# A change to a kernel

A Trainium2 kernel in raw Bass. Each change is traced through the code before it is run; then its result is given, and at the end why.

## The inputs

From the reference program:

~~~python
D_MODEL = 1024
BATCH = 1
SEQ = 256
DEPTH = 1
GRID_W = 64
EPS = 1e-6
GLA_HEADS = 4
GLA_DK = 64
GLA_DV = 128
GLA_RANK = 16
GLA_NORMALIZER = 16.0
GLA_CHUNK = 64
ATT_HEADS = 8
ATT_KV_HEADS = 2
ATT_DH = 64
Q_BLOCK = 128
ROPE_THETA = 10000.0
N_EXPERTS = 32
TOP_K = 4
D_FF = D_MODEL
SWIGLU_ALPHA = 1.702
SWIGLU_LIMIT = 7.0
EXPERT_BLOCK = 256
GLA_QK = GLA_HEADS * GLA_DK
GLA_V = GLA_HEADS * GLA_DV
ATT_Q = ATT_HEADS * ATT_DH
ATT_KV = ATT_KV_HEADS * ATT_DH
D_MIX = GLA_V + ATT_Q
IN_SPLITS = (GLA_QK, GLA_QK, GLA_V, GLA_V, GLA_RANK, GLA_RANK, ATT_Q, ATT_KV, ATT_KV)
D_IN = GLA_QK * 2 + GLA_V * 2 + GLA_RANK * 2 + ATT_Q + ATT_KV * 2
kernel_name = "hybrid_gla_axialgqa_moe_encoder"
_drawn_inputs = setup_inputs
def setup_inputs(seed: int = 0) -> dict:
    key = jax.random.key(seed)
    ks = jax.random.split(key, 20)
    f32 = jnp.float32
    L = DEPTH
    def nrm(k, shape, scale):
        return jax.random.normal(k, shape, f32) * scale
    def gain(k, shape):
        return 1.0 + 0.05 * jax.random.normal(k, shape, f32)
    return {
        "x": nrm(ks[0], (BATCH, SEQ, D_MODEL), 1.0),
        "mix_norm_g": gain(ks[1], (L, D_MODEL)),
        "w_in": nrm(ks[2], (L, D_MODEL, D_IN), D_MODEL ** -0.5),
        "w_gate_f": nrm(ks[3], (L, GLA_RANK, GLA_QK), GLA_RANK ** -0.5),
        "b_gate_f": nrm(ks[4], (L, GLA_QK), 0.1),
        "w_gate_b": nrm(ks[5], (L, GLA_RANK, GLA_QK), GLA_RANK ** -0.5),
        "b_gate_b": nrm(ks[6], (L, GLA_QK), 0.1),
        "gla_head_g": gain(ks[7], (L, GLA_DV)),
        "q_norm_g": gain(ks[8], (L, ATT_DH)),
        "k_norm_g": gain(ks[9], (L, ATT_DH)),
        "w_out": nrm(ks[10], (L, D_MIX, D_MODEL), D_MIX ** -0.5),
        "ffn_norm_g": gain(ks[11], (L, D_MODEL)),
        "w_router": nrm(ks[12], (L, D_MODEL, N_EXPERTS), D_MODEL ** -0.5),
        "b_router": nrm(ks[13], (L, N_EXPERTS), 0.01),
        "w1": nrm(ks[14], (L, N_EXPERTS, D_MODEL, 2 * D_FF), D_MODEL ** -0.5),
        "b1": nrm(ks[15], (L, N_EXPERTS, 2 * D_FF), 0.02),
        "w2": nrm(ks[16], (L, N_EXPERTS, D_FF, D_MODEL), D_FF ** -0.5),
        "b2": nrm(ks[17], (L, N_EXPERTS, D_MODEL), 0.02),
        "final_norm_g": gain(ks[18], (D_MODEL,)),
    }
def setup_inputs(seed=0):
    import zlib
    import numpy as np
    out = dict(_drawn_inputs(seed))
    spreads = {}
    factors = {'q_norm_g': 4.03, 'k_norm_g': 3.393, 'b1': 5.42, 'b2': 6.244}
    for name, (base, spread) in spreads.items():
        noise = np.random.default_rng([zlib.crc32(name.encode()), seed]).standard_normal(out[name].shape)
        drawn = base * np.exp(spread * noise) if base else spread * noise
        out[name] = __import__('jax').numpy.asarray(drawn.astype(out[name].dtype))
    for name, factor in factors.items():
        out[name] = (out[name] * factor).astype(out[name].dtype)
    return out
~~~

## The kernel

This version passes the check below. Parts that the changes do not touch are left out, as marked.

~~~python
from contextlib import ExitStack
import numpy as np
import concourse.bass as bass
from concourse import mybir
F32 = mybir.dt.float32
I32 = mybir.dt.int32
U32 = mybir.dt.uint32
BF16 = mybir.dt.bfloat16
ALU = mybir.AluOpType
ACT = mybir.ActivationFunctionType
AX = mybir.AxisListType
P = 128
SEQ = 256
TILES = SEQ // P
D = 1024
KD = D // P
EPS = 1e-6
GRID_W = 64
GLA_HEADS, DK, DV, RANK, CHUNK = 4, 64, 128, 16, 64
GLA_NORMALIZER = 16.0
CHUNKS = SEQ // CHUNK
HEADS, KV_HEADS, DH = 8, 2, 64
ROPE_THETA = 10000.0
EXPERTS, TOP_K, FF = 32, 4, 1024
PARTS = 3
ALPHA, LIMIT = 1.702, 7.0
# ... lines 27 to 36 left out
CAP = 64
GROUPS = P // CAP
ROUNDS = SEQ // CAP
FG = FF // GROUPS
SUB = FG // P
SLOTS = 8
SLOT = 4096
B_ROWS = PARTS * EXPERTS
CONSTS = 4
LATE = 2
SENTINEL = 3e38
WORK = 14080
# ... lines 49 to 56 stand in the diff
W2_CHUNKS = FF // (W2_ROWS * P)
PER_EXPERT = W1_CHUNKS + W2_CHUNKS
# ... lines 59 to 71 stand in the diff
    p = np.arange(P)
    ident = np.eye(P)
    slots = np.tile(np.arange(1, CAP + 1), (P, GROUPS))
# ... lines 75 to 78 left out
    before = as_bf16_pairs(p[:, None] < p[None, :])
# ... lines 80 to 93 left out
def encoder_layer(nc, x, w_in, w_out, w_router, w1, b1, w2, b2, gate_w, columns, rows, final_g,
                  c_keep, c_front, later, split, out):
    ctx = ExitStack()
    with ctx:
        def sb(name, shape, dt=F32):
            return ctx.enter_context(nc.sbuf_tensor(name, shape, dt))[tuple(slice(None) for _ in shape)]
        def sem(name):
            return ctx.enter_context(nc.semaphore(name))
        ring = sb("ring", [P, SLOTS * SLOT])
# ... lines 103 to 105 left out
        ident, slots = ckeep[:, 0:P], ckeep[:, P:2 * P]
# ... lines 107 to 109 left out
        biases = sb("biases", [P, D])
# ... lines 111 to 114 left out
        gated = wr_sb.rearrange("p k e -> p (k e)").rearrange("p (t c) -> p t c", c=P)
# ... lines 116 to 120 left out
        work = sb("work", [P, WORK])
        class Carve:
            def __init__(self, base, start=0):
                self.base, self.at = base, start
            def __call__(self, *shape):
                n = int(np.prod(shape))
                piece = self.base[:, self.at:self.at + n]
                self.at += n
                if len(shape) == 2:
                    piece = piece.rearrange("p (a b) -> p a b", b=shape[1])
                elif len(shape) == 3:
                    piece = piece.rearrange("p (a b c) -> p a b c", b=shape[1], c=shape[2])
                return piece
# ... lines 134 to 175 left out
        scratch = Carve(ring, 5 * SLOT)
        gA, gM, gB, gX = (scratch(4, SEQ) for _ in range(4))
        decayed = Carve(ring, KD * D_IN)
# ... lines 179 to 185 stand in the diff
        at_split = KD * SEQ + (OUTSIDE - 1) * SLOT
        early_rows = [tok.rearrange("p t d -> p (t d)"), work[:, at_split:at_split + SLOT // W1_ROWS]]
        back = Carve(work)
        chosen = back(TILES * EXPERTS // 2).bitcast(BF16).rearrange("p (t e) -> p t e", e=EXPERTS)
        weight = back(TILES, EXPERTS)
        rank_t = back(TILES, TABLE)
        gate_t = back(TILES, TABLE)
        onehot = back(TILES, CAP)
        gatedT = back(TILES, P)
        xg = back(KD * CAP)
        res = back(D // GROUPS)
        assert back.at <= KD * SEQ
        back = Carve(work, at_split + SLOT // W1_ROWS)
        at_glu = back.at
        glu = back(FG)
        lin = back(FG)
        rows_sb = glu
        part_sb = back(TILES, P)
        gateT = part_sb.rearrange("p t c -> p (t c)")
# ... lines 205 to 215 stand in the diff
            gv_sb gr_sb gr_sig swish_done sg_done qkT_ps qkT_sb
            score_ps nmax_done prob_done prob_normed probT_ps probT_a probT_v attT_ps attT_sb att_used
            backward_ps mix_ps mix_a mix_done ogla_ps ogla_sq ogla_var ogla_rstd ogla_sb
            glaT_ps glaT_v glaT_a h_ps h_done hsq var2 rstd2 hT_ps hT_v hT_a
# ... lines 220 to 232 stand in the diff
        MIX = (2, 5)
# ... lines 234 to 246 stand in the diff
        def row_of(chunk, r, width):
            return chunk[r] if isinstance(chunk, list) else chunk[:, r * width:(r + 1) * width]
        @block.sync
        def _(sp):
            sp.dma_start(h[:, 0, :], x[0:P, :]).then_inc(S.x0_in, 16)
            sp.dma_start(h[:, 1, :], x[P:SEQ, :]).then_inc(S.x1_in, 16)
            for k in range(KD):
                sp.dma_start(w_in_sb[:, k, :], w_in[k * P:(k + 1) * P, :]).then_inc(win_in[k], 16)
# ... lines 255 to 265 left out
            for u in range(W1_RUN):
                for r in range(W1_RUN):
                    sp.dma_start(ffn_pairs[u * P // W1_RUN:(u + 1) * P // W1_RUN, r:KD:W1_RUN],
                                 columns[r:P:W1_RUN, KD + u:2 * KD:W1_RUN],
                                 allow_slow_non_contiguous=True).then_inc(S.pairs_in, 16)
            for kv in range(KV_HEADS):
                sp.dma_start(w_out_att[kv * DH:(kv + 1) * DH, :, :],
                             w_out[GLA_V + kv * 4 * DH:GLA_V + (kv + 1) * 4 * DH, :].rearrange("(b p) n -> p b n", p=DH))\
                    .then_inc(S.w_out_att_in, 16)
            sp.dma_start(w_out_gla, w_out[0:GLA_V, :].rearrange("(k p) n -> p k n", p=P)).then_inc(S.w_out_gla_in, 16)
            def rows_of(e, r):
                if r < W1_CHUNKS:
                    return w1[e].rearrange("(c p r) n -> c p (r n)", p=P, r=W1_RUN)[r // PAIR]
# ... lines 279 to 289 stand in the diff
            def load_early(i):
                load(early[i], early_in[i], EARLY[i] // PER_EXPERT, EARLY[i] % PER_EXPERT)
            def load_split(i):
                e, r = divmod(EARLY[i], PER_EXPERT)
                assert r < W1_CHUNKS
                n = SLOT // W1_ROWS
                for j in range(W1_ROWS):
                    at = r % PAIR * SLOT + j * n
# ... lines 298 to 305 left out
            sp.wait_ge(S.ogla_ps, 1)
            for i in range(OUTSIDE - 1):
                load_early(i)
            sp.wait_ge(S.att_used, 1)
            first_ring(6)
            sp.wait_ge(S.glaT_ps, TILES)
            load_split(OUTSIDE - 1)
            sp.wait_ge(S.h_ps, 2 * TILES)
# ... lines 314 to 348 stand in the diff
                    sp.dma_start(out[0:P, 0:512], tok[:, 0, 0:512]).then_inc(S.stored, 16)
                sp.wait_ge(S.fin_v, t + 1)
                sp.dma_start(out[t * P:(t + 1) * P, 512:D], tok[:, t, 512:D]).then_inc(S.stored, 16)
            sp.wait_ge(S.stored, 16 * 2 * TILES)
        @block.gpsimd
        def _(pool):
# ... lines 355 to 372 left out
            pool.wait_ge(S.const_in, 16 * CONSTS)
            pool.wait_ge(S.swish_done, TILES)
            sg8 = sg.rearrange("p t (h d) -> p (t h) d", d=DV)
            pool.tensor_tensor(sg8, sg8, head_g.rearrange("p (o d) -> p o d", o=1).broadcast_to([P, TILES * GLA_HEADS, DV]),
                               ALU.mult).then_inc(S.sg_done, 1)
            pool.wait_ge(S.ogla_var, 1)
            rsqrt(stat[:, 56:64], stat[:, 48:56], 8).then_inc(S.ogla_rstd, 1)
# ... lines 380 to 385 stand in the diff
        @block.scalar
        def _(act):
            act.dma_start(col, columns).then_inc(S.col_in, 16)
            act.wait_ge(S.x0_in, 16)
            nc.scalar.activation(rot.rearrange("p a b -> p (a b)")[:, 0:D], h[:, 0, :], ACT.Square,
                                 accum_out=stat[:, 0:1]).then_inc(S.sq_done, 1)
            act.wait_ge(S.col_in, 16)
            for k in (2, 3, 6, 7):
                act.wait_ge(S.xT_ps, k // 2 + 1)
                nc.scalar.activation(turned[:, k, :], bank[7][:, (k % 2) * SEQ:(k % 2 + 1) * SEQ], ACT.Copy,
                                     scale=mix_g[:, k:k + 1]).then_inc(S.xT_a, 1)
# ... lines 397 to 399 left out
            def query_out(t):
                nc.scalar.activation(raw[:, t, 0:ATT_Q].rearrange("p (b k d) -> p k b d", k=KV_HEADS, d=DH),
                                     bank[3 + t][:, :].rearrange("p (k b d) -> p k b d", k=KV_HEADS, d=DH), ACT.Copy,
                                     scale=stat[:, 4 + t:5 + t]).then_inc(S.raw_sb, 1)
            act.wait_ge(S.pass1, 2)
            query_out(0)
            for t in range(TILES):
                inv = stat[:, 4 + t:5 + t]
                nc.scalar.activation(raw[:, t, ATT_Q:QK], bank[0][:, t * SEQ:t * SEQ + ATT_KV], ACT.Copy,
                                     scale=inv).then_inc(S.raw_sb, 1)
                nc.scalar.activation(av[:, t, :], bank[0][:, t * SEQ + ATT_KV:(t + 1) * SEQ], ACT.Copy,
                                     scale=inv).then_inc(S.raw_sb, 1)
# ... lines 412 to 505 left out
            act.wait_ge(S.gathered, 1)
            nc.scalar.activation(rows_sb[:, SEQ:2 * SEQ], bank[6][:, 0:SEQ], ACT.Copy).then_inc(S.rows_done, 1)
            def rows_out(n):
# ... lines 509 to 514 stand in the diff
                rows_out(n + 1)
                act.wait_ge(S.hidT_ps, n + 1)
                nc.scalar.activation(hidT, bank[5][:, :].rearrange("p (s q) -> p s q", q=P), ACT.Copy)\
                    .then_inc(S.hidT_sb, 1)
                act.wait_ge(S.gatedT_ps, n + 1)
                nc.scalar.activation(gatedT, bank[7][:, 0:SEQ].rearrange("p (t q) -> p t q", q=P), ACT.Copy)\
# ... lines 521 to 548 stand in the diff
                                     accum_out=stat[:, 8 + i:9 + i]).then_inc(S.ysq, 1)
            act.wait_ge(S.combined, rounds * (TILES * EXPERTS) + (TILES * (EXPERTS - 1) + 1))
            square_y(0)
            square_y(1)
            act.wait_ge(S.combined, rounds * (TILES * EXPERTS) + (TILES * (EXPERTS - 1) + 2))
# ... lines 554 to 562 left out
        def _(dve):
# ... lines 564 to 590 left out
            def part_of(i, n=1):
                rows_ = slice(i * EXPERTS, (i + n) * EXPERTS)
                return nc.vector.tensor_copy(b1_parts[rows_, :], b1_wide[rows_, :])
            def rest_of(i):
                rows_ = slice(i * EXPERTS, (i + 1) * EXPERTS)
# ... lines 596 to 798 left out
            def bias_select(n):
                nc.vector.tensor_scalar(sel, slots[0:B_ROWS, 0:CAP], 0.0, pick[0:B_ROWS, bass.ds(n, 1)], ALU.mult, ALU.add)\
                    .then_inc(S.sel_ready, 1)
# ... lines 802 to 856 left out
            def later_rounds():
# ... lines 858 to 864 left out
                for r in range(1, ROUNDS):
                    last = nc.vector.tensor_scalar(stat[0:1, 12 + r:13 + r], stat[0:1, 12:13], CAP * r + 0.5, None, ALU.is_gt)
                step(last)
                step(nc.vector.tensor_reduce(stat[0:1, 16:17], stat[0:1, 13:12 + ROUNDS], AX.X, ALU.add))
                nc.vector.tensor_copy(extra[0:1, 0:1], stat[0:1, 16:17]).then_inc(S.extra_done, 1)
            def gather_mask(n):
                for t in range(TILES):
# ... lines 872 to 881 stand in the diff
                dve.wait_ge(S.half_gathered, 1)
                nc.vector.tensor_copy(rows_sb[:, 0:SEQ], bank[3][:, 0:SEQ]).then_inc(S.half_rows, 1)
            def half_out(half, b):
                n = KD // 2
                runs = W1_RUN // GROUPS
                dve.wait_ge((S.half_turned, S.turned_ps)[half], 1)
                nc.vector.tensor_tensor(xg[:, half * n * CAP:(half + 1) * n * CAP].rearrange("p (j r c) -> p j r c", j=GROUPS, c=CAP),
# ... lines 889 to 900 stand in the diff
                nc.vector.tensor_scalar(glu, bank[2][:, :], LIMIT, None, ALU.min).then_inc(S.glu_ready, 1)
                nc.vector.tensor_scalar(lin, bank[5][:, :], LIMIT, -LIMIT, ALU.min, ALU.max).then_inc(S.dve_step, 1)
                dve.wait_ge(S.dve_step, n * 2 + (base + 1))
                nc.vector.scalar_tensor_tensor(lin, lin, 1.0, glu, ALU.add, ALU.mult).then_inc(S.dve_step, 1)
# ... lines 905 to 911 stand in the diff
            half_rows_out()
# ... lines 913 to 915 left out
            later_rounds()
# ... lines 917 to 948 stand in the diff
            def mean_y(t):
                nc.vector.tensor_tensor(stat[:, t:t + 1], stat[:, 8 + 2 * t:9 + 2 * t], stat[:, 9 + 2 * t:10 + 2 * t], ALU.add)\
                    .then_inc(S.ysum, 1)
                dve.wait_ge(S.ysum, t + 1)
                mean_eps(stat[:, 2 + t:3 + t], stat[:, t:t + 1], D).then_inc(S.var3, 1)
            def scaled(t):
# ... lines 955 to 961 stand in the diff
            dve.wait_ge(S.ysq, 2)
# ... lines 963 to 970 left out
        def _(pe):
            mm = nc.tensor.matmul
# ... lines 973 to 1223 left out
            def of_group(columns_, g, j):
                n = W2_RUN // GROUPS
                return columns_[:, g * FF:(g + 1) * FF].rearrange("p (m r) -> p m r", r=W2_RUN)[:, :, j * n:(j + 1) * n]
            def start_hidden(n):
                pe.wait_ge(S.sel_ready, n + 1)
                for g in range(2):
                    for j in range(GROUPS):
                        mm(bank[(2, 5)[g]][j * CAP:(j + 1) * CAP, :], sel, of_group(b1_parts, g, j),
                           start=True, stop=False, skip_group_check=True)
# ... lines 1233 to 1258 left out
            def add_row(i):
                t, nb = divmod(i, 2)
# ... lines 1261 to 1265 left out
            RUNS = W1_RUN // GROUPS
# ... lines 1267 to 1275 left out
            def turn_first(half):
                pe.wait_ge((S.half_rows, S.rows_done)[half], 1)
                apart = rows_sb[:, half * RUNS * P:(half + 1) * RUNS * P].rearrange("p (m r) -> p m r", r=RUNS)
# ... lines 1279 to 1281 left out
            def gather(n):
                pe.wait_ge(S.onehot_ready, n + 1)
                pe.wait_ge(S.xg_ready, n)
                if not isinstance(n, int) or n >= 2:
                    pe.wait_ge(S.res_ready, n - 1)
                for t in range(TILES):
                    for j in range(GROUPS):
# ... lines 1289 to 1312 stand in the diff
                    if c in EARLY:
                        i = EARLY.index(c)
                        pe.wait_ge(early_in[i], 16 if i < OUTSIDE - 1 else 16 * W1_ROWS)
                        return early[i] if i < OUTSIDE - 1 else early_rows
                    s = ring_slot(c)
# ... lines 1318 to 1364 stand in the diff
                    start_hidden(n)
                    pe.wait_ge(S.xg_ready, n + 1)
# ... lines 1367 to 1444 stand in the diff
    from concourse.bass_utils import run_bass_kernel_spmd
# ... lines 1446 to 1451 left out
    rows = np.concatenate([np.asarray(v).reshape(-1) for v in (q_norm_g, k_norm_g, gla_head_g, b_router)])
# ... lines 1453 to 1482 left out
~~~

## The check

Each version is built for the chip and then run in the instruction-level simulator with its race detector on. The run must end, and the outputs must be finite and agree with the reference within bounds. A version can fail by a data race, a semaphore race, a deadlock, NaN or inf, wrong values, a read of memory that it has not written, or a refusal by the build. The simulator fills memory that was never written with NaN and refuses most reads of bytes that still belong to an earlier tile.

## Change 1, to the kernel above

~~~diff
--- before.py
+++ after.py
@@ -49,8 +49,7 @@
 EARLY = (19, 31, 49)
 OUTSIDE = len(EARLY)
 TURN = 1
-PAIRS_FROM = 72
-FINE = (3, 4, 5)
+PAIRS_FROM = 50
 W1_ROWS = SLOT // (2 * FF)
 W2_ROWS = SLOT // D
 W1_CHUNKS = KD // W1_ROWS
@@ -59,13 +58,22 @@
 UNROLL = 4
 PER_BODY = UNROLL * PER_EXPERT
 PAIR = 2
-WRITTEN = 4
-BIAS_AT, RESIDUAL_AT = 13, 15
+LAST_TWO = 2
+WRITTEN = 10
+BIAS_AT, RESIDUAL_AT, GAIN_AT = 6, 7, 9
 W1_RUN = PAIR * W1_ROWS
 W2_RUN = PAIR * W2_ROWS
-assert W2_RUN * P == FF and (PAIRS_FROM - OUTSIDE + TURN) % PAIR == 0 and PAIRS_FROM % SLOTS == 0
+assert W2_RUN * P == FF and (PAIRS_FROM - OUTSIDE + TURN) % PAIR == 0
+assert max(EARLY) < PAIRS_FROM <= WRITTEN * PER_EXPERT - SLOTS and PAIRS_FROM % PAIR == 0
+assert BIAS_AT < GAIN_AT < WRITTEN and EARLY[0] < GAIN_AT * PER_EXPERT
 assert PER_BODY % SLOTS == 0 and EXPERTS % UNROLL == 0 and W2_CHUNKS == GROUPS and W2_ROWS == SUB
 LOADS_PER_BODY = PER_BODY // SLOTS
+BODIES = EXPERTS // UNROLL
+HEAD = WRITTEN % UNROLL
+assert (EXPERTS - LAST_TWO - WRITTEN) % UNROLL == 0 and HEAD == LAST_TWO
+LAST_CHUNKS = [(EXPERTS - 2, r) for r in range(W1_CHUNKS)] + [(EXPERTS - 1, r) for r in range(W1_CHUNKS)] \
+    + [(e, W1_CHUNKS + s) for e in (EXPERTS - 2, EXPERTS - 1) for s in range(W2_CHUNKS)]
+FINE_FROM = 2 * W1_CHUNKS
 TABLE = ROUNDS * EXPERTS + UNROLL
 ATT_PAIRS = HEADS // KV_HEADS
 def shape_constants():
@@ -179,7 +187,6 @@
         kk = decayed(4, 7, CHUNK)
         assert decayed.at <= 5 * SLOT
         w_in_sb = ring[:, 0:KD * D_IN].rearrange("p (k n) -> p k n", n=D_IN)
-        fin_g = ring[:, 0:D]
         w_out_att = ring[:, 6 * SLOT:7 * SLOT].rearrange("p (k n) -> p k n", n=D)
         w_out_gla = ring[:, 7 * SLOT:8 * SLOT].rearrange("p (k n) -> p k n", n=D)
         early = [work[:, KD * SEQ + i * SLOT:KD * SEQ + (i + 1) * SLOT] for i in range(OUTSIDE - 1)]
@@ -205,11 +212,21 @@
         hidT = back(SUB, P)
         left = Carve(work, at_split)(TILES, D)
         assert back.at <= WORK
+        end = Carve(work, KD * SEQ)
+        fin_g = end(D)
+        one_row = end(P)[B_ROWS:B_ROWS + 1, :]
+        gain_row = biases[B_ROWS:B_ROWS + 1, :]
+        xg_last = end(KD * CAP)
+        hidT_last = end(SUB, P)
+        gatedT_last = end(TILES, P)
+        res_last = end(D // GROUPS)
+        sig_last = end(FG)
+        assert end.at <= KD * SEQ + SLOT
         b1_wide = tok.rearrange("p t d -> p (t d)")
         hT = [turned[:, :, 0:P], Carve(work, at_glu)(KD, P)]
         ffn_pairs = sb("ffn_pairs", [P, KD])
         bank = [ctx.enter_context(nc.psum_tensor(f"bank{i}", [P, 512], F32))[:, :] for i in range(8)]
-        names = """x0_in x1_in ident_done col_in const_in late_in w_out_att_in w_out_gla_in fin_g_in b1_in b2_in pairs_in stored
+        names = """x0_in x1_in ident_done col_in const_in late_in w_out_att_in w_out_gla_in gain_in b1_in b2_in pairs_in stored
             sq_done var_done rstd_done xT_ps xT_v xT_a diag_done rms_ps rms_sb pass1 pass2 pass3
             zg_tok zgT_ps zg_sb gqk_sb raw_sb raw_sq hvar_done hrstd_done rope_done wr_done
             gates_ps gates_sb gabs gln arg_done exp_done gla_ready kk_done
@@ -220,13 +237,15 @@
             parts_ps part_sb_done logit_ps top_done wexp_done chosen_done rank_ps count_ps tables_done gateT_ps gateT_sb extra_done
             onehot_ready onehot_first half_gathered half_rows half_turned half_xg gathered rows_done turned_ps xg_ready glu_ready sig_ready hid_ready combined
             gated_ready gatedT_ps gatedT_sb hidT_ps hidT_sb res_ready chunk_used
+            one_done gain_ps gain_sb lin_out lin_swished
             y_gained ysq ysum var3 fin_a fin_v
             dve_step pool_step b1_split marks sel_ready""".split()
         S = type("Semaphores", (), {n: sem(n) for n in names})
         win_in = [sem(f"win_in{k}") for k in range(KD)]
         slot_in = [sem(f"slot_in{s}") for s in range(SLOTS)]
         pair_in = [sem(f"pair_in{s}") for s in range(SLOTS // PAIR)]
-        piece_in = [sem(f"piece_in{i}") for i in range(GROUPS * len(FINE))]
+        piece_in = win_in
+        assert len(piece_in) == GROUPS * (len(LAST_CHUNKS) - FINE_FROM)
         early_in = [sem(f"early_in{s}") for s in range(OUTSIDE)]
         Y = (0, 1, 3, 4)
         PAIR_BANKS = ((0, 1), (3, 4))
@@ -234,13 +253,17 @@
         VALUES, BACKWARD = 6, 7
         PARTS_BANK = (6, 0)
         block = ctx.enter_context(nc.Block())
-        ring_chunks = [c for c in range(WRITTEN * PER_BODY) if c not in EARLY]
+        ring_chunks = [c for c in range(WRITTEN * PER_EXPERT) if c not in EARLY]
         def slot_of(c):
             return (c - OUTSIDE + TURN) % SLOTS
         def ring_slot(c):
             return (ring_chunks.index(c) + TURN) % SLOTS
         def slot(s):
             return ring[:, s * SLOT:(s + 1) * SLOT]
+        def singles(s):
+            return (PAIRS_FROM - 1 - OUTSIDE - (s - TURN) % SLOTS) // SLOTS + 1
+        def last_slot(j):
+            return slot_of(HEAD * PER_EXPERT + j)
         def halves(tile, i):
             n = W2_ROWS // GROUPS
             return tile.rearrange("p (m r) -> p m r", r=W2_ROWS)[:, :, i * n:(i + 1) * n]
@@ -279,11 +302,12 @@
                 return w2[e].rearrange("(p r) n -> p (r n)", r=W2_RUN)
             def load(to, loaded, e, r):
                 sp.dma_start(to, rows_of(e, r)[:, r % PAIR * SLOT:(r % PAIR + 1) * SLOT]).then_inc(loaded, 16)
-            def load_pieces(to, e, r):
+            def load_pieces(j, to, e, r):
                 for i in range(GROUPS):
                     n = SLOT // GROUPS
                     at = r % PAIR * SLOT + i * n
-                    sp.dma_start(to[:, i * n:(i + 1) * n], rows_of(e, r)[:, at:at + n]).then_inc(piece_in[FINE.index(r) * GROUPS + i], 16)
+                    sp.dma_start(to[:, i * n:(i + 1) * n], rows_of(e, r)[:, at:at + n])\
+                        .then_inc(piece_in[(j - FINE_FROM) * GROUPS + i], 16)
             def first_ring(s):
                 c = (s - TURN) % SLOTS
                 load(slot(s), slot_in[s], c // PER_EXPERT, c % PER_EXPERT)
@@ -314,35 +338,37 @@
             first_ring(7)
             def load_pair(s, e, r):
                 sp.dma_start(ring[:, s * SLOT:(s + PAIR) * SLOT], rows_of(e, r)).then_inc(pair_in[s // PAIR], 16)
+            bias_used = BIAS_AT * PER_EXPERT + PER_EXPERT
+            gain_sent = False
             for i in range(SLOTS, len(ring_chunks)):
                 c, s = ring_chunks[i], ring_slot(ring_chunks[i])
+                if not gain_sent and ring_chunks[i - SLOTS] + 1 >= bias_used:
+                    sp.wait_ge(S.chunk_used, bias_used)
+                    sp.dma_start(gain_row, final_g).then_inc(S.gain_in, 16)
+                    gain_sent = True
                 if c < PAIRS_FROM:
                     sp.wait_ge(S.chunk_used, ring_chunks[i - SLOTS] + 1)
                     load(slot(s), slot_in[s], c // PER_EXPERT, c % PER_EXPERT)
                 elif c % PAIR == 0:
-                    sp.wait_ge(S.chunk_used, ring_chunks[i - SLOTS] + PAIR)
+                    sp.wait_ge(S.chunk_used, ring_chunks[i - SLOTS + PAIR - 1] + 1)
                     load_pair(s, c // PER_EXPERT, c % PER_EXPERT)
+            assert gain_sent
             sp.wait_ge(S.extra_done, 1)
             rounds = sp.value_load(extra[0:1, 0:1], min_val=0, max_val=ROUNDS - 1)
-            bodies = EXPERTS // UNROLL
-            last = rounds * bodies + (bodies - 1)
-            with sp.Fori(WRITTEN, last) as it:
-                for u in range(0, PER_BODY, PAIR):
+            last = rounds * BODIES + (BODIES - 1)
+            with sp.Fori(WRITTEN // UNROLL, last) as it:
+                for u in range(HEAD * PER_EXPERT, HEAD * PER_EXPERT + PER_BODY, PAIR):
                     q, r = divmod(u, PER_EXPERT)
                     s = slot_of(u)
                     sp.wait_ge(S.chunk_used, it * PER_BODY + (u - SLOTS + PAIR))
                     load_pair(s, (it * UNROLL + q) % EXPERTS, r)
-            for u in range(PER_BODY):
-                q, r = divmod(u, PER_EXPERT)
-                sp.wait_ge(S.chunk_used, last * PER_BODY + (u - SLOTS + 1))
-                if q == UNROLL - 1 and r in FINE:
-                    load_pieces(slot(slot_of(u)), EXPERTS - 1, r)
+            for j, (e, r) in enumerate(LAST_CHUNKS):
+                s = last_slot(j)
+                sp.wait_ge(S.chunk_used, last * PER_BODY + (HEAD * PER_EXPERT + j - SLOTS + 1))
+                if j < FINE_FROM:
+                    load(slot(s), slot_in[s], e, r)
                 else:
-                    load(slot(slot_of(u)), slot_in[slot_of(u)], EXPERTS - UNROLL + q, r)
-            final_first = (EXPERTS - 1) * PER_EXPERT
-            assert slot_of(final_first) == 0
-            sp.wait_ge(S.chunk_used, last * PER_BODY + (final_first % PER_BODY + 1))
-            sp.dma_start(fin_g, final_g.broadcast_to([P, D])).then_inc(S.fin_g_in, 16)
+                    load_pieces(j, slot(s), e, r)
             for t in range(TILES):
                 if t == 0:
                     sp.wait_ge(S.fin_a, 1)
@@ -380,6 +406,8 @@
             for t in range(TILES):
                 pool.wait_ge(S.var2, t + 1)
                 rsqrt(stat[:, 4 + t:5 + t], stat[:, 2 + t:3 + t], 1).then_inc(S.rstd2, 1)
+            pool.wait_ge(S.chunk_used, EARLY[0] + 1)
+            pool.memset(one_row, 1.0).then_inc(S.one_done, 1)
             for t in range(TILES):
                 pool.wait_ge(S.var3, t + 1)
                 rsqrt(stat[:, 4 + t:5 + t], stat[:, 2 + t:3 + t], 1).then_inc(S.rstd2, 1)
@@ -509,6 +537,10 @@
                 act.wait_ge(S.gathered, n + 1)
                 act.wait_ge(S.hid_ready, n)
                 nc.scalar.activation(rows_sb, bank[6][:, :], ACT.Copy).then_inc(S.rows_done, 1)
+            def spread_gain():
+                for nb in range(2):
+                    act.wait_ge(S.gain_ps, nb + 1)
+                    nc.scalar.activation(fin_g[:, nb * 512:(nb + 1) * 512], bank[7][:, :], ACT.Copy).then_inc(S.gain_sb, 1)
             def expert(n):
                 act.wait_ge(S.glu_ready, n + 1)
                 nc.scalar.activation(bank[2][:, :], glu, ACT.Sigmoid, scale=ALPHA).then_inc(S.sig_ready, 1)
@@ -521,28 +553,37 @@
                     .then_inc(S.gatedT_sb, 1)
                 act.wait_ge(S.chunk_used, (n + 1) * PER_EXPERT)
                 nc.scalar.activation(res, bank[6][:, :], ACT.Copy).then_inc(S.res_ready, 1)
-            for n in range(UNROLL):
+            for n in range(WRITTEN):
+                if n == GAIN_AT:
+                    spread_gain()
                 expert(n)
-            bodies = EXPERTS // UNROLL
             act.wait_ge(S.extra_done, 1)
             rounds = act.value_load(extra[0:1, 0:1], min_val=0, max_val=ROUNDS - 1)
-            with act.Fori(1, rounds * bodies + (bodies - 1)) as it:
-                for q in range(UNROLL):
+            with act.Fori(WRITTEN // UNROLL, rounds * BODIES + (BODIES - 1)) as it:
+                for q in range(HEAD, HEAD + UNROLL):
                     expert(it * UNROLL + q)
-            final = rounds * EXPERTS + (EXPERTS - 1)
-            for q in range(UNROLL - 1):
-                expert(rounds * EXPERTS + (EXPERTS - UNROLL + q))
-            for i in range(GROUPS):
-                act.wait_ge(S.glu_ready, final + (i + 1))
-                nc.scalar.activation(halves(bank[2][:, :], i), halves(glu, i), ACT.Sigmoid, scale=ALPHA).then_inc(S.sig_ready, 1)
-                act.wait_ge(S.hidT_ps, final + (i + 1))
-                nc.scalar.activation(hidT[:, 2 * i:2 * i + 2, :], bank[(6, 2)[i]][:, 0:SEQ].rearrange("p (r q) -> p r q", q=P), ACT.Copy)\
-                    .then_inc(S.hidT_sb, 1)
-            act.wait_ge(S.gatedT_ps, final + 1)
-            nc.scalar.activation(gatedT, bank[7][:, 0:SEQ].rearrange("p (t q) -> p t q", q=P), ACT.Copy)\
-                .then_inc(S.gatedT_sb, 1)
-            act.wait_ge(S.chunk_used, (final + 1) * PER_EXPERT)
+            n = rounds * EXPERTS + (EXPERTS - 2)
+            def swish(n):
+                act.wait_ge(S.glu_ready, n + 1)
+                nc.scalar.activation(sig_last, glu, ACT.Sigmoid, scale=ALPHA).then_inc(S.sig_ready, 1)
+            def gates_out(n, to):
+                act.wait_ge(S.gatedT_ps, n + 1)
+                nc.scalar.activation(to, bank[7][:, 0:SEQ].rearrange("p (t q) -> p t q", q=P), ACT.Copy).then_inc(S.gatedT_sb, 1)
+            def hidden_out(n, to, b):
+                act.wait_ge(S.hidT_ps, n + 1)
+                nc.scalar.activation(to, bank[b][:, :].rearrange("p (s q) -> p s q", q=P), ACT.Copy).then_inc(S.hidT_sb, 1)
+            rows_out(n + 1)
+            gates_out(n, gatedT_last)
+            swish(n)
+            hidden_out(n, hidT, 7)
+            act.wait_ge(S.hid_ready, n + 1)
+            swish(n + 1)
+            gates_out(n + 1, gatedT)
+            hidden_out(n + 1, hidT_last, 5)
+            act.wait_ge(S.chunk_used, n * PER_EXPERT + (FINE_FROM + W2_CHUNKS))
             nc.scalar.activation(res, bank[6][:, :], ACT.Copy).then_inc(S.res_ready, 1)
+            act.wait_ge(S.chunk_used, n * PER_EXPERT + len(LAST_CHUNKS))
+            nc.scalar.activation(res_last[:, 0:256], bank[2][:, 0:256], ACT.Copy).then_inc(S.res_ready, 1)
             def square_y(i):
                 t, nb = divmod(i, 2)
                 nc.scalar.activation(left[:, t, nb * 512:(nb + 1) * 512], bank[Y[i]][:, :], ACT.Square,
@@ -872,10 +913,10 @@
                     last = nc.vector.tensor_scalar(onehot[:, t, :], slots[:, 0:CAP], rank_t[:, t, bass.ds(n, 1)],
                                                    stat[:, 4 + t:5 + t], ALU.is_equal, ALU.mult)
                 last.then_inc(S.onehot_ready, 1)
-            def gathered_out(n):
+            def gathered_out(n, to, b):
                 dve.wait_ge(S.turned_ps, n + 1)
-                nc.vector.tensor_tensor(xg.rearrange("p (h r c) -> p h r c", h=GROUPS, c=CAP),
-                                        bank[2][:, :].rearrange("p (r h c) -> p h r c", h=GROUPS, c=CAP),
+                nc.vector.tensor_tensor(to.rearrange("p (h r c) -> p h r c", h=GROUPS, c=CAP),
+                                        bank[b][:, :].rearrange("p (r h c) -> p h r c", h=GROUPS, c=CAP),
                                         ffn_pairs.rearrange("p (h r o) -> p h r o", h=GROUPS, o=1).broadcast_to([P, GROUPS, W1_RUN, CAP]),
                                         ALU.mult).then_inc(S.xg_ready, 1)
             def half_rows_out():
@@ -889,12 +930,14 @@
                                         bank[b][:, SEQ:2 * SEQ].rearrange("p (r j c) -> p j r c", j=GROUPS, c=CAP),
                                         ffn_pairs[:, half * n:(half + 1) * n].rearrange("p (j r o) -> p j r o", j=GROUPS, o=1)
                                         .broadcast_to([P, GROUPS, runs, CAP]), ALU.mult).then_inc((S.half_xg, S.xg_ready)[half], 1)
-            def expert(n):
+            def gated_out(n):
                 dve.wait_ge(S.gatedT_ps, n)
                 for t in range(TILES):
                     last = nc.vector.tensor_scalar(gated[:, t, :], slots, rank_t[:, t, bass.ds(n, 1)],
                                                    gate_t[:, t, bass.ds(n, 1)], ALU.is_equal, ALU.mult)
                 last.then_inc(S.gated_ready, 1)
+            def expert(n):
+                gated_out(n)
                 dve.wait_ge(S.gathered, n + 1)
                 gather_mask(n + 1)
                 dve.wait_ge(S.chunk_used, n * PER_EXPERT + W1_CHUNKS)
@@ -905,7 +948,7 @@
                 dve.wait_ge(S.dve_step, n * 2 + (base + 2))
                 dve.wait_ge(S.sig_ready, n + 1)
                 nc.vector.tensor_tensor(lin, lin, bank[2][:, :], ALU.mult).then_inc(S.hid_ready, 1)
-                gathered_out(n + 1)
+                gathered_out(n + 1, xg, 2)
                 bias_select(n + 1)
             first_mask(0)
             first_mask(1)
@@ -917,32 +960,34 @@
             dve.wait_ge(S.gateT_ps, 1)
             nc.vector.tensor_copy(gateT[B_ROWS:P, :], bank[7][B_ROWS:P, 0:SEQ]).then_inc(S.gateT_sb, 1)
             base = steps[0]
-            for n in range(UNROLL):
+            for n in range(WRITTEN):
                 expert(n)
-            bodies = EXPERTS // UNROLL
             dve.wait_ge(S.extra_done, 1)
             rounds = dve.value_load(extra[0:1, 0:1], min_val=0, max_val=ROUNDS - 1)
-            with dve.Fori(1, rounds * bodies + (bodies - 1)) as it:
-                for q in range(UNROLL):
+            with dve.Fori(WRITTEN // UNROLL, rounds * BODIES + (BODIES - 1)) as it:
+                for q in range(HEAD, HEAD + UNROLL):
                     expert(it * UNROLL + q)
-            final = rounds * EXPERTS + (EXPERTS - 1)
-            for q in range(UNROLL - 1):
-                expert(rounds * EXPERTS + (EXPERTS - UNROLL + q))
-            dve.wait_ge(S.gatedT_ps, final)
-            for t in range(TILES):
-                last = nc.vector.tensor_scalar(gated[:, t, :], slots, rank_t[:, t, bass.ds(final, 1)],
-                                               gate_t[:, t, bass.ds(final, 1)], ALU.is_equal, ALU.mult)
-            last.then_inc(S.gated_ready, 1)
-            dve.wait_ge(S.chunk_used, final * PER_EXPERT + W1_CHUNKS)
-            for i in range(GROUPS):
-                lin_i = halves(lin, i)
-                nc.vector.tensor_scalar(halves(glu, i), halves(bank[2][:, :], i), LIMIT, None, ALU.min).then_inc(S.glu_ready, 1)
-                nc.vector.tensor_scalar(lin_i, halves(bank[5][:, :], i), LIMIT, -LIMIT, ALU.min, ALU.max).then_inc(S.dve_step, 1)
-                dve.wait_ge(S.dve_step, final * 2 + (base + 2 * i + 1))
-                nc.vector.scalar_tensor_tensor(lin_i, lin_i, 1.0, halves(glu, i), ALU.add, ALU.mult).then_inc(S.dve_step, 1)
-                dve.wait_ge(S.dve_step, final * 2 + (base + 2 * i + 2))
-                dve.wait_ge(S.sig_ready, final + (i + 1))
-                nc.vector.tensor_tensor(lin_i, lin_i, halves(bank[2][:, :], i), ALU.mult).then_inc(S.hid_ready, 1)
+            n = rounds * EXPERTS + (EXPERTS - 2)
+            def swiglu(n, turn, w1_done):
+                dve.wait_ge(S.chunk_used, w1_done)
+                nc.vector.tensor_scalar(glu, bank[2][:, :], LIMIT, None, ALU.min).then_inc(S.glu_ready, 1)
+                nc.vector.tensor_scalar(lin, bank[5][:, :], LIMIT, -LIMIT, ALU.min, ALU.max).then_inc(S.lin_out, 1)
+                dve.wait_ge(S.lin_out, turn)
+                nc.vector.scalar_tensor_tensor(lin, lin, 1.0, glu, ALU.add, ALU.mult).then_inc(S.lin_swished, 1)
+                dve.wait_ge(S.lin_swished, turn)
+                dve.wait_ge(S.sig_ready, n + 1)
+                nc.vector.tensor_tensor(lin, lin, sig_last, ALU.mult).then_inc(S.hid_ready, 1)
+            gated_out(n)
+            dve.wait_ge(S.gathered, n + 1)
+            gather_mask(n + 1)
+            gated_out(n + 1)
+            gathered_out(n + 1, xg_last, 7)
+            bias_select(n + 1)
+            swiglu(n, 1, n * PER_EXPERT + W1_CHUNKS)
+            dve.wait_ge(S.hidT_ps, n + 1)
+            swiglu(n + 1, 2, n * PER_EXPERT + FINE_FROM)
+            dve.wait_ge(S.chunk_used, n * PER_EXPERT + len(LAST_CHUNKS))
+            nc.vector.tensor_copy(res_last[:, 256:512], bank[2][:, 256:512]).then_inc(S.res_ready, 1)
             def gained(t, nb):
                 cols = slice(nb * 512, (nb + 1) * 512)
                 nc.vector.tensor_tensor(tok[:, t, cols], bank[Y[2 * t + nb]][:, :], fin_g[:, cols], ALU.mult).then_inc(S.y_gained, 1)
@@ -955,7 +1000,7 @@
                 dve.wait_ge(S.rstd2, TILES + t + 1)
                 nc.vector.scalar_tensor_tensor(tok[:, t, 512:D], bank[Y[2 * t + 1]][:, :], stat[:, 4 + t:5 + t], fin_g[:, 512:D],
                                                ALU.mult, ALU.mult).then_inc(S.fin_v, 1)
-            dve.wait_ge(S.fin_g_in, 16)
+            dve.wait_ge(S.gain_sb, 2)
             dve.wait_ge(S.combined, rounds * (TILES * EXPERTS) + (TILES * (EXPERTS - 1) + 1))
             dve.wait_ge(S.ysq, 1)
             gained(0, 0)
@@ -1289,24 +1334,32 @@
                         last = mm(bank[6][j * CAP:(j + 1) * CAP, :], onehot[:, t, :], h[:, t, j * 512:(j + 1) * 512],
                                   start=t == 0, stop=t == TILES - 1, skip_group_check=True)
                 last.then_inc(S.gathered, 1)
-            def turn_rows(n):
+            def turn_rows(n, b):
                 pe.wait_ge(S.rows_done, n + 1)
                 apart = rows_sb.rearrange("p (m r) -> p m r", r=W1_RUN)
                 for r in range(W1_RUN):
-                    last = nc.tensor.transpose(bank[2][:, r * P:(r + 1) * P], apart[:, :, r], ident)
+                    last = nc.tensor.transpose(bank[b][:, r * P:(r + 1) * P], apart[:, :, r], ident)
                 last.then_inc(S.turned_ps, 1)
+            def spread_gain(c):
+                if c % 2 == 0:
+                    pe.wait_ge(S.gatedT_sb, GAIN_AT)
+                    pe.wait_ge(S.one_done, 1)
+                    pe.wait_ge(S.gain_in, 16)
+                    if c > 0:
+                        pe.wait_ge(S.gain_sb, c // 2)
+                    mm(bank[7][:, :], one_row, gain_row[:, c * 256:(c + 2) * 256], start=True, stop=True).then_inc(S.gain_ps, 1)
             def add_h(i):
                 t, nb = divmod(i, 2)
                 mm(bank[Y[i]][:, :], ident, h[:, t, nb * 512:(nb + 1) * 512], start=False, stop=False, skip_group_check=True)
-            def combine(i, start=False, stop=False):
+            def combine(i, start=False, stop=False, columns_=gatedT, rows_=res):
                 t, j = divmod(i, 2)
-                last = mm(bank[Y[i]][:, :], gatedT[j * CAP:(j + 1) * CAP, t, :], res[j * CAP:(j + 1) * CAP, :],
+                last = mm(bank[Y[i]][:, :], columns_[j * CAP:(j + 1) * CAP, t, :], rows_[j * CAP:(j + 1) * CAP, :],
                           start=start, stop=stop, skip_group_check=True)
                 if j == 1:
                     last.then_inc(S.combined, 1)
-            def nth_in_body(u):
-                return u // SLOTS + 1
-            def loaded(q, r, it, final_body):
+            def nth_pair(u):
+                return (u - PAIRS_FROM) // SLOTS + 1
+            def loaded(q, r, it):
                 u = q * PER_EXPERT + r
                 if isinstance(it, int):
                     c = it * PER_BODY + u
@@ -1318,47 +1371,40 @@
                     if c < PAIRS_FROM:
                         pe.wait_ge(slot_in[s], (ring_chunks.index(c) // SLOTS + 1) * 16)
                     elif r % PAIR == 0:
-                        pe.wait_ge(pair_in[s // PAIR], ((c - PAIRS_FROM) // SLOTS + 1) * 16)
+                        pe.wait_ge(pair_in[s // PAIR], nth_pair(c) * 16)
                     return slot(s)
                 s = slot_of(u)
-                if final_body:
-                    singles = (PAIRS_FROM - 1 - OUTSIDE - (s - TURN) % SLOTS) // SLOTS + 1
-                    pe.wait_ge(slot_in[s], (singles + nth_in_body(u)) * 16)
-                elif r % PAIR == 0:
-                    pe.wait_ge(pair_in[s // PAIR], (it * LOADS_PER_BODY + (nth_in_body(u) - PAIRS_FROM // SLOTS)) * 16)
+                if r % PAIR == 0:
+                    pe.wait_ge(pair_in[s // PAIR], (it * LOADS_PER_BODY + nth_pair(u)) * 16)
                 return slot(s)
-            def slot_for(q, r):
-                return slot(slot_of(q * PER_EXPERT + r))
-            def last_hidden(n, q):
-                def turn(i):
-                    pe.wait_ge(S.hid_ready, n + (i + 1))
-                    apart = lin.rearrange("p (m r) -> p m r", r=W2_ROWS)
-                    for r in range(2):
-                        last = nc.tensor.transpose(bank[(6, 2)[i]][:, r * P:(r + 1) * P], apart[:, :, 2 * i + r], ident)
-                    last.then_inc(S.hidT_ps, 1)
-                def second_layer(s, r):
-                    chunk = slot_for(q, W1_CHUNKS + s)
+            def first_layer(chunk, c, x):
+                for r in range(W1_ROWS):
+                    k = c * W1_ROWS + r
                     for j in range(GROUPS):
-                        last = mm(bank[6][j * CAP:(j + 1) * CAP, :], hidT[:, r, s * CAP:(s + 1) * CAP],
+                        for g in range(2):
+                            last = mm(bank[(2, 5)[g]][j * CAP:(j + 1) * CAP, :], x[:, k * CAP:(k + 1) * CAP],
+                                      of_group(row_of(chunk, r, 2 * FF), g, j), start=False, stop=k == KD - 1,
+                                      skip_group_check=True)
+                return last
+            def second_layer(chunk, s, rows_, b, hidden):
+                for r in rows_:
+                    for j in range(GROUPS):
+                        last = mm(bank[b][j * CAP:(j + 1) * CAP, :], hidden[:, r, s * CAP:(s + 1) * CAP],
                                   row_of(chunk, r, D)[:, j * 512:(j + 1) * 512], start=s == 0 and r == 0,
                                   stop=s == W2_CHUNKS - 1 and r == W2_ROWS - 1, skip_group_check=True)
-                    return last
+                return last
+            def turn_hidden(n, b):
+                pe.wait_ge(S.hid_ready, n + 1)
+                apart = lin.rearrange("p (m r) -> p m r", r=W2_ROWS)
+                for r in range(W2_ROWS):
+                    last = nc.tensor.transpose(bank[b][:, r * P:(r + 1) * P], apart[:, :, r], ident)
+                last.then_inc(S.hidT_ps, 1)
+            def turn_gated(n):
                 pe.wait_ge(S.gated_ready, n + 1)
-                pe.wait_ge(S.gatedT_sb, n)
                 for t in range(TILES):
                     last = nc.tensor.transpose(bank[7][:, t * P:(t + 1) * P], gated[:, t, :], ident)
                 last.then_inc(S.gatedT_ps, 1)
-                turn(0)
-                for s in range(W2_CHUNKS):
-                    for r in range(W2_ROWS):
-                        if r % 2 == 0:
-                            pe.wait_ge(piece_in[FINE.index(W1_CHUNKS + s) * GROUPS + r // 2], 16)
-                            pe.wait_ge(S.hidT_sb, n + (1 if s == 0 and r == 0 else 2))
-                        if s == 0 and r == 1:
-                            turn(1)
-                        last = second_layer(s, r)
-                    last.then_inc(S.chunk_used, 1)
-            def expert(n, q, it, first=False, second=False, rows=None, final=False, final_body=False):
+            def expert(n, q, it, first=False, second=False, rows=None):
                 if first:
                     pe.wait_ge(S.half_xg, 1)
                 else:
@@ -1367,78 +1413,97 @@
                 for c in range(W1_CHUNKS):
                     if first and c == W1_CHUNKS // 2:
                         pe.wait_ge(S.xg_ready, 1)
-                    fine = final and c in FINE
-                    chunk = slot_for(q, c) if fine else loaded(q, c, it, final_body)
-                    for r in range(W1_ROWS):
-                        k = c * W1_ROWS + r
-                        if fine:
-                            pe.wait_ge(piece_in[FINE.index(c) * GROUPS + r], 16)
-                        for j in range(GROUPS):
-                            for g in range(2):
-                                last = mm(bank[(2, 5)[g]][j * CAP:(j + 1) * CAP, :], xg[:, k * CAP:(k + 1) * CAP],
-                                          of_group(row_of(chunk, r, 2 * FF), g, j), start=False, stop=k == KD - 1,
-                                          skip_group_check=True)
-                    last.then_inc(S.chunk_used, 1)
+                    first_layer(loaded(q, c, it), c, xg).then_inc(S.chunk_used, 1)
                     if first and c == 0:
                         turn_first(1)
                     if first and c == 1:
                         turn_gates()
                     if rows:
                         rows(c)
-                if not final:
-                    gather(n + 1)
+                gather(n + 1)
                 if not first:
                     pe.wait_ge(S.res_ready, n)
                     if second:
                         pe.wait_ge(S.extra_done, 1)
                     for i in range(4):
                         combine(i, start=second)
-                if final:
-                    last_hidden(n, q)
-                    return
-                pe.wait_ge(S.hid_ready, n + 1)
-                apart = lin.rearrange("p (m r) -> p m r", r=W2_ROWS)
-                for r in range(W2_ROWS):
-                    last = nc.tensor.transpose(bank[5][:, r * P:(r + 1) * P], apart[:, :, r], ident)
-                last.then_inc(S.hidT_ps, 1)
-                pe.wait_ge(S.gated_ready, n + 1)
+                turn_hidden(n, 5)
                 if first:
                     pe.wait_ge(S.gateT_sb, 1)
                 else:
                     pe.wait_ge(S.gatedT_sb, n)
-                for t in range(TILES):
-                    last = nc.tensor.transpose(bank[7][:, t * P:(t + 1) * P], gated[:, t, :], ident)
-                last.then_inc(S.gatedT_ps, 1)
-                turn_rows(n + 1)
+                if rows == spread_gain:
+                    pe.wait_ge(S.gain_sb, 2)
+                turn_gated(n)
+                turn_rows(n + 1, 2)
                 pe.wait_ge(S.hidT_sb, n + 1)
                 for s in range(W2_CHUNKS):
-                    chunk = loaded(q, W1_CHUNKS + s, it, final_body)
-                    for r in range(W2_ROWS):
-                        for j in range(GROUPS):
-                            last = mm(bank[6][j * CAP:(j + 1) * CAP, :], hidT[:, r, s * CAP:(s + 1) * CAP],
-                                      row_of(chunk, r, D)[:, j * 512:(j + 1) * 512], start=s == 0 and r == 0,
-                                      stop=s == W2_CHUNKS - 1 and r == W2_ROWS - 1, skip_group_check=True)
-                    last.then_inc(S.chunk_used, 1)
+                    second_layer(loaded(q, W1_CHUNKS + s, it), s, range(W2_ROWS), 6, hidT).then_inc(S.chunk_used, 1)
+            def last_two(n):
+                def one_chunk(j, x):
+                    s = last_slot(j)
+                    pe.wait_ge(slot_in[s], (singles(s) + 1) * 16)
+                    first_layer(slot(s), j % W1_CHUNKS, x).then_inc(S.chunk_used, 1)
+                def one_piece(j, i, b, hidden):
+                    pe.wait_ge(piece_in[(j - FINE_FROM) * GROUPS + i], 32)
+                    rows_ = range(i * W2_ROWS // GROUPS, (i + 1) * W2_ROWS // GROUPS)
+                    last = second_layer(slot(last_slot(j)), j % W2_CHUNKS, rows_, b, hidden)
+                    if i == GROUPS - 1:
+                        last.then_inc(S.chunk_used, 1)
+                start_hidden(n)
+                pe.wait_ge(S.xg_ready, n + 1)
+                one_chunk(0, xg)
+                gather(n + 1)
+                one_chunk(1, xg)
+                pe.wait_ge(S.gatedT_sb, n)
+                turn_gated(n)
+                one_chunk(2, xg)
+                pe.wait_ge(S.gatedT_sb, n + 1)
+                turn_rows(n + 1, 7)
+                one_chunk(3, xg)
+                pe.wait_ge(S.res_ready, n)
+                for i in range(4):
+                    combine(i)
+                pe.wait_ge(S.lin_out, 1)
+                start_hidden(n + 1)
+                pe.wait_ge(S.xg_ready, n + 2)
+                one_chunk(4, xg_last)
+                turn_hidden(n, 7)
+                for j in range(5, FINE_FROM):
+                    one_chunk(j, xg_last)
+                pe.wait_ge(S.hidT_sb, n + 1)
+                one_piece(8, 0, 6, hidT)
+                one_piece(8, 1, 6, hidT)
+                turn_gated(n + 1)
+                one_piece(9, 0, 6, hidT)
+                turn_hidden(n + 1, 5)
+                one_piece(9, 1, 6, hidT)
+                pe.wait_ge(S.hidT_sb, n + 2)
+                one_piece(10, 0, 2, hidT_last)
+                pe.wait_ge(S.res_ready, n + 1)
+                for i in range(4):
+                    combine(i, columns_=gatedT_last)
+                one_piece(10, 1, 2, hidT_last)
+                one_piece(11, 0, 2, hidT_last)
+                one_piece(11, 1, 2, hidT_last)
+                pe.wait_ge(S.gatedT_sb, n + 2)
+                pe.wait_ge(S.res_ready, n + 3)
+                for i in range(4):
+                    combine(i, stop=True, rows_=res_last)
             first_gather(0, 0)
             first_gather(0, 1)
             first_gather(1, 0)
             turn_first(0)
             first_gather(1, 1)
-            for n in range(WRITTEN * UNROLL):
+            for n in range(WRITTEN):
                 expert(n, n % UNROLL, n // UNROLL, first=n == 0, second=n == 1,
-                       rows=add_row if n == BIAS_AT else add_h if n == RESIDUAL_AT else None)
-            bodies = EXPERTS // UNROLL
+                       rows={BIAS_AT: add_row, RESIDUAL_AT: add_h, GAIN_AT: spread_gain}.get(n))
             pe.wait_ge(S.extra_done, 1)
             rounds = pe.value_load(extra[0:1, 0:1], min_val=0, max_val=ROUNDS - 1)
-            with pe.Fori(WRITTEN, rounds * bodies + (bodies - 1)) as it:
-                for q in range(UNROLL):
+            with pe.Fori(WRITTEN // UNROLL, rounds * BODIES + (BODIES - 1)) as it:
+                for q in range(HEAD, HEAD + UNROLL):
                     expert(it * UNROLL + q, q, it)
-            for q in range(UNROLL):
-                expert(rounds * EXPERTS + (EXPERTS - UNROLL + q), q, rounds * bodies + (bodies - 1),
-                       final=q == UNROLL - 1, final_body=True)
-            pe.wait_ge(S.res_ready, rounds * EXPERTS + EXPERTS)
-            for i in range(4):
-                combine(i, stop=True)
+            last_two(rounds * EXPERTS + (EXPERTS - 2))
 def kernel(x, mix_norm_g, w_in, w_gate_f, b_gate_f, w_gate_b, b_gate_b, gla_head_g, q_norm_g, k_norm_g,
            w_out, ffn_norm_g, w_router, b_router, w1, b1, w2, b2, final_norm_g):
     import concourse.bacc as bacc
~~~

### Trace

1. The diff in order.
   - Constants: `PAIRS_FROM = 50`, `FINE` removed, `WRITTEN = 10` (now experts, not bodies), `BIAS_AT, RESIDUAL_AT, GAIN_AT = 6, 7, 9`, plus `HEAD`, `BODIES`, `LAST_CHUNKS`, `FINE_FROM`.
   - Buffers: `fin_g` leaves the ring for `end`, a carve of `work` from column 2048, beside `one_row`, `xg_last`, `hidT_last`, `gatedT_last`, `res_last`, `sig_last`. `gain_row` is a row of `biases`.
   - Semaphores: `gain_in`, `one_done`, `gain_ps`, `gain_sb`, `lin_out`, `lin_swished`; `piece_in = win_in`.
   - SP: gain DMA, pair loads from chunk 50, loop over u = 12..35, last 12 chunks.
   - Pool: memset of `one_row`.
   - ACT: `spread_gain`, ten written experts, straight-line ending.
   - DVE: `gated_out`, `swiglu`, new ending.
   - PE: `spread_gain`, helper split, `last_two`, banks 2, 5, 6, 7.

2. Constants. `W1_ROWS` = 4096/2048 = 2, `W2_ROWS` = 4, `W1_CHUNKS` = 4, `W2_CHUNKS` = 2, `PER_EXPERT` = 6, `PER_BODY` = 24, `LOADS_PER_BODY` = 3. (50-3+1)%2 = 0; 49 < 50 <= 60-8; (32-2-10)%4 = 0; `HEAD` = 2. Every printed assert holds.

3. Space. `end` takes 1024+128+512+512+256+512+512 = 3456 columns of the 4096 allowed. That is `early[0]`, holding chunk 19. Could the memset hit it while it is in use? `pool.wait_ge(S.chunk_used, EARLY[0] + 1)` asks for 20, after chunk 19's matmuls. `fin_g` is first written after `gain_ps`, in expert 9, later still on PE.

4. Written loads. Indices 39 and 40 of `ring_chunks` are chunks 41 and 42. Chunk 50 has index 47, slot 0, and waits 43, covering both. Chunk 56 replaces 47 and 48 and waits 49. Chunk 58 replaces 50 and 51 and waits 52. In the loop, it = 2, u = 12 is chunk 60: SP waits 54, so 52 and 53 are done. PE waits `it * 3 + nth_pair(12)` = 6 + (-4) = 2 on `pair_in[1]`, and chunk 60 is its second load after 52. At it = 6 the experts are 26..29. These counts agree.

5. Last chunks. With rounds = 0, last = 7 and 7*24+12 = 180 = 30*6. Chunk j waits 180+j-7, the release of its slot's former content. `singles(0)` is (46-7)//8+1 = 5 and `singles(7)` is 6, matching indices 0..46. Each slot takes one further single load for j < 8, so `singles(s) + 1` is right. `piece_in` needs 32 because each `win_in` already holds 16, so the old increment alone cannot meet it.

6. Gain. The DMA waits `chunk_used` 42, after expert 6 and its `add_row`, so the old bias row has been read by then. The operands both start at partition 96 with K = 1, a legal row position by the Trainium skill's TensorE page. Bank 7 is free after `gatedT_sb` 9. For c = 0 and 2 the columns are 0:512 and 512:1024, with `gain_sb` 1 between them and `gain_sb` 2 before `turn_gated`. ACT enters `spread_gain` after `expert(8)`, whose last wait is `chunk_used` 54, already reached. No cycle arises there.

7. Entry to the ending, n = 30, rounds = 0. Experts 0..29 have each raised `hid_ready` once on DVE, so it is 30; `turn_hidden` waiting for `n + 1` agrees with one increment per expert. `rows_done` is 31: one for row 0, then `rows_out(1)` to `rows_out(30)`. `gatedT_sb` is 30, `gatedT_ps` 30, `turned_ps` 31.

8. PE: `start_hidden(30)`, chunk 0, `gather(31)`, chunk 1. DVE's `gated_out(30)` needs `gatedT_ps` 30, then `gathered` 31, then `gather_mask(31)` raises `onehot_ready` to 32. `gather(31)` asks for that, `xg_ready` 31 and `res_ready` 30, all available. `gathered` becomes 32. `turn_gated(30)` runs with `gatedT_sb` 30 and `gated_ready` 31, giving `gatedT_ps` 31. PE runs chunk 2 and stops at `pe.wait_ge(S.gatedT_sb, n + 1)`, that is 31.

9. ACT begins its ending with `rows_out(n + 1)`, so the argument is 31. The unchanged body is `act.wait_ge(S.gathered, n + 1)` (32, met) and `act.wait_ge(S.hid_ready, n)` (31). Which instruction raises `hid_ready` to 31? In the regular `expert(n)`, `rows_out(n + 1)` comes after expert n's sigmoid, and DVE raises `hid_ready` before its own `gathered_out(n + 1, ...)`. That satisfies the wait, which guards `rows_sb = glu`. In the ending the raise is inside `swiglu(n, 1, ...)` for n = 30.

10. DVE after `gather_mask(31)`: `gated_out(31)` needs `gatedT_ps` 31, met. Next is `gathered_out(n + 1, xg_last, 7)`, whose first line is `dve.wait_ge(S.turned_ps, n + 1)` with argument 31, so 32. Only `turn_rows(31, 7)` on PE raises it. `swiglu(30)` lies behind this wait in DVE's stream.

11. Does PE reach `turn_rows(n + 1, 7)`? It is first held at `gatedT_sb` 31, which ACT raises in `gates_out(n, gatedT_last)`, after `rows_out(31)`. Past that, `turn_rows` would wait `rows_done` 32, raised by `rows_out(31)` itself. So ACT waits for DVE's `hid_ready` 31, DVE waits for PE's `turned_ps` 32, and PE waits for ACT. Could another increment break the ring? `hid_ready` is raised only on DVE, at `lin`'s last multiply in `expert` and in `swiglu`; both come earlier or lie behind the blocked wait. SP and Pool raise none of the three. With rounds > 0, 32*rounds shifts every count alike, so the ring remains.

12. Remaining places. After that point `lin_out` and `lin_swished` turns 1 and 2 match two `swiglu` calls. `res_ready` n + 3 equals 31, then ACT's second copy and DVE's copy give 33, with n + 3 = 33. `piece_in` halves match rows 0..1 and 2..3. None of this is reached.

13. Weighing. No earlier fault shows in the loads, the gain path or the loop. The circular wait at the start of the last two experts is certain on every schedule: `rows_out` carries a wait for expert 30's hidden values, yet the ending needs those rows before `swiglu(30)`. The forecast is that the run never ends, with ACT, DVE and PE each holding the next.

Verdict before the run: it deadlocks (chance of passing: 4 in 100).

### Result

The version deadlocked.

~~~text
DeadlockException: Deadlock detected!
simulate(): machine quiescent with 12 timeline(s) still parked — deadlock:
  Core 0: ACT waits for DVE, DVE waits for PE, PE waits for ACT.
  The program has branches, so an instruction said to be still to come may never run.
  Core 0: ACT is stuck at I-766 (Activation, kernel.py:539): hid_ready (Sem204) is 30 and must be >= 31. DVE I-1653 (TensorTensor, kernel.py:979) would add 1, but comes 8 instructions after I-1634, where DVE is stuck; 1 more instruction would add to it.
  Core 0: DVE is stuck at I-1634 (TensorTensor, kernel.py:918): turned_ps (Sem200) is 31 and must be >= 32. PE I-3503 (Matmult, kernel.py:1341) would add 1, but comes 4 instructions after I-3499, where PE is stuck.
  Core 0: PE is stuck at I-3499 (EventSemaphore, just before kernel.py:1341): gatedT_sb 
~~~

## Trying a fix

Steps 9 to 11 found this ring: ACT I-766 wants hid_ready 31 at 30, DVE I-1634 turned_ps 32 at 31, PE I-3499 gatedT_sb (cut there). A repair that keeps the ending's order must publish row set 31 after `gathered` 32, without expert 30's hidden values.

~~~diff
--- before.py
+++ after.py
@@ -573,5 +573,6 @@
                 act.wait_ge(S.hidT_ps, n + 1)
                 nc.scalar.activation(to, bank[b][:, :].rearrange("p (s q) -> p s q", q=P), ACT.Copy).then_inc(S.hidT_sb, 1)
-            rows_out(n + 1)
+            act.wait_ge(S.gathered, n + 2)
+            nc.scalar.activation(rows_sb, bank[6][:, :], ACT.Copy).then_inc(S.rows_done, 1)
             gates_out(n, gatedT_last)
             swish(n)
~~~

ACT already waited for `hid_ready` 30 in `expert(29)`, so the old `glu` is free, and DVE rewrites it only after `turned_ps` 32. `gathered` 32 orders the reads of the previous rows. `rows_done` still reaches 32. The new risk is the never-executed ending: its counts for banks 2, 5, 6 and 7 and `res_ready` 33 agree on recount, but ACT and DVE both read bank 2 at the end. Passing is likely. Chance of passing: 85 in 100.

The patched version failed with a data race.

~~~text
PsumBankConflict: PSUM bank conflict (core 0): Activation READ(bank2) and the earlier DVE READ(bank2) both use PSUM bank 2, partitions 0-31, and nothing orders them: the earlier instruction is DVE instruction #505 and engine Activation is only synchronized with DVE instructions through #504. Two engines may not access one 2048-byte PSUM bank within the same 32-partition quadrant at the same time, reads included and whether or not their bytes overlap (here partitions 0-127 on DVE and 0-127 on Activation): the bank is one single-ported RAM per partition and the hardware does not arbitrate. On trn2 the NEFF runs to completion and NRT reports TRAINIUM_NC_ERROR_TYPE_PSUM_COLLISION (NRT_EXEC_COMPLETED_WITH_ERR, code 1004), a colliding read can return corrupted data and a colliding Activation or DVE write is mostly dropped; measured for every pairing of a PE write, an Activation read or write and a DVE read or write in one block, clean across quadrants and across banks. Order the two with a semaphore wait, or put them on different banks. (neuron-cc's scheduler fences such pairs, in a pass c
~~~

### A second try, on top of the first

The first fault is gone: the ring broke, and a fault it hid now shows. The message, cut at its end, says an Activation read of bank 2 is unordered with DVE instruction #505, also a read there; ACT is synchronized through #504 only. Both engines wait `chunk_used` at `n * PER_EXPERT + len(LAST_CHUNKS)`, 192 for rounds = 0. ACT then copies `bank[2][:, 0:256]` and DVE `bank[2][:, 256:512]`, over all partitions. The added `res_last` copies set this off, because disjoint columns still share a bank. A repair that keeps the two copies on two engines and in bank 2 needs an order between them. The DVE increment takes `res_ready` from 31 to 32, so an ACT wait for `n + 2` supplies it and keeps both copies. Other printed bank 2, 5, 6 and 7 accesses in the ending are ordered.

~~~diff
--- before.py
+++ after.py
@@ -585,4 +585,5 @@
             nc.scalar.activation(res, bank[6][:, :], ACT.Copy).then_inc(S.res_ready, 1)
             act.wait_ge(S.chunk_used, n * PER_EXPERT + len(LAST_CHUNKS))
+            act.wait_ge(S.res_ready, n + 2)
             nc.scalar.activation(res_last[:, 0:256], bank[2][:, 0:256], ACT.Copy).then_inc(S.res_ready, 1)
             def square_y(i):
~~~

ACT's `res` copy makes `res_ready` 31 and only DVE's copy can make it 32, so ACT reads bank 2 after DVE. DVE needs just `chunk_used` 192, so no ring forms, and ACT's copy still gives PE its 33. The early increment cannot disturb PE's wait for 31, since `chunk_used` 192 follows it. The remaining risk is an untried conflict in the final norm or a wrong value. Chance of passing: 86 in 100.

The patched version passed the check.

The run confirms both waits together in the simulator: the ending completes with right values and no bank conflict. The patched version was not run on a chip. The second patch cures the PSUM fault, since ACT's read of bank 2 now follows DVE's. It gives up the overlap of the two halves of the `res_last` copy, so their split over two engines no longer runs side by side. The printed code shows no other place to mend.

## Why change 1 failed

The first of two rules decides the deadlock, and the second decides the fault behind it. The first is in the code's waits and each engine's order: an awaited increment must not lie behind work that the waiting engine feeds only after that wait. In the passing kernel, DVE raised `hid_ready` for the expert before its `gathered_out(n + 1)`, so the same wait was satisfiable. A chip would hang too: the Trainium skill's hang page lists unsatisfiable semaphore waits as a cause.

The second is on the Trainium skill's PSUM page: ACT and DVE may not access one bank in the same 32-partition quadrant at once, reads and disjoint columns included. On a chip colliding reads mostly return wrong data. Before the change the last `res` was copied out by ACT alone.

The trace in hindsight. The forecast was right. Step 11 decided it, closing the ring prepared by steps 9 and 10.

Step 12 is false in "`res_ready` n + 3 equals 31": with n = 30, n + 1 is 31 and n + 3 is 33, as its own end says. It also checked only counts there and missed a second fault: ACT and DVE both read `bank[2]` after the same `chunk_used` count with nothing between them. The first try's run stopped on that, and the patched version orders the two. It lay behind the ring and played no part in the deadlock.

Step 6's claim that the bias row was read by `chunk_used` 42 rests on left-out lines of `add_row`.

To carry over. When a software-pipelined loop's last trips are unrolled and reordered, expand each reused helper's waits with its actual argument and check that the awaited increment does not now lie behind the work that helper feeds. Where the new ending splits a PSUM bank's copy over two engines, check for an order between them as well as the counts.
